# Indexer score matmuls interleaved inside the input-projection matmul groups, with their slots moved by one on all three compute engines

A Trainium2 kernel in raw Bass, reviewed for correctness before it was run.

## The reference

~~~python
import math
import jax, jax.numpy as jnp
from jax import lax
import numpy as np
D_MODEL = 1024
BATCH = 1
SEQ = 512
DEPTH = 2
N_MEM = 256
A_HEADS = 8
A_HEAD_DIM = 64
A_WIDTH = A_HEADS * A_HEAD_DIM
KV_RANK = 128
IDX_HEADS = 8
IDX_DIM = 32
TOPK_MAX = 256
Q_BLOCK = 128
POOL_WINDOWS = (2, 4, 8, 16)
N_POOL_GROUPS = 4
POOL_GROUP = 64
POOL_WIDTH = N_POOL_GROUPS * POOL_GROUP
C_HEADS = 4
C_HEAD_DIM = 64
C_WIDTH = C_HEADS * C_HEAD_DIM
N_BRANCH = 3
REL_BUCKETS = 32
REL_MAX_DIST = 128
D_FF = 2816
EPS = 1e-6
NEG = -1e30
IN_SPLITS = (A_WIDTH, KV_RANK, IDX_HEADS * IDX_DIM, IDX_DIM, IDX_HEADS,
             POOL_WIDTH, C_WIDTH, N_BRANCH * D_MODEL)
IN_WIDTH = sum(IN_SPLITS)
kernel_name = "hybrid_dsa_pool_memattn_macaron"
def _split_points(sizes):
    pts, acc = [], 0
    for s in sizes[:-1]:
        acc += s
        pts.append(acc)
    return pts
def rmsnorm(x, g):
    xf = x.astype(jnp.float32)
    y = xf * lax.rsqrt(jnp.mean(xf * xf, axis=-1, keepdims=True) + EPS)
    return (y * g.astype(jnp.float32)).astype(x.dtype)
def swiglu(x, w_in, w_out):
    a, b = jnp.split(x @ w_in, 2, axis=-1)
    return (jax.nn.silu(a) * b) @ w_out
def t5_bucket(dist):
    max_exact = REL_BUCKETS // 2
    n = jnp.maximum(dist, 0)
    nf = jnp.maximum(n, 1).astype(jnp.float32)
    large = max_exact + (jnp.log(nf / max_exact) / math.log(REL_MAX_DIST / max_exact)
                         * (REL_BUCKETS - max_exact)).astype(jnp.int32)
    large = jnp.minimum(large, REL_BUCKETS - 1)
    return jnp.where(n < max_exact, n, large)
def dsa_attention(q, c_kv, iq, ik, iw, w_uk, w_uv, rel_bias):
    B, S = q.shape[0], q.shape[1]
    k_sel = min(TOPK_MAX, S // 4)
    n_blk = S // Q_BLOCK
    q_lat = jnp.einsum('bshd,rhd->bshr', q, w_uk)
    key_pos = jnp.arange(S)
    scale = A_HEAD_DIM ** -0.5
    idx_scale = IDX_DIM ** -0.5
    w_scale = IDX_HEADS ** -0.5
    def block(i):
        start = i * Q_BLOCK
        qp = start + jnp.arange(Q_BLOCK)
        iq_b = lax.dynamic_slice_in_dim(iq, start, Q_BLOCK, axis=1)
        iw_b = lax.dynamic_slice_in_dim(iw, start, Q_BLOCK, axis=1)
        ql_b = lax.dynamic_slice_in_dim(q_lat, start, Q_BLOCK, axis=1)
        dots = jax.nn.relu(jnp.einsum('bqhd,bkd->bqhk', iq_b, ik) * idx_scale)
        score = jnp.einsum('bqh,bqhk->bqk', iw_b * w_scale, dots).astype(jnp.float32)
        causal = key_pos[None, :] <= qp[:, None]
        score = jnp.where(causal[None], score, -jnp.inf)
        _, idx = lax.top_k(score, k_sel)
        valid = idx <= qp[None, :, None]
        c_sel = jax.vmap(lambda c, j: c[j])(c_kv, idx)
        logits = jnp.einsum('bqhr,bqkr->bqhk', ql_b, c_sel).astype(jnp.float32) * scale
        bias = rel_bias[t5_bucket(qp[None, :, None] - idx)]
        logits = logits + jnp.transpose(bias, (0, 1, 3, 2)).astype(jnp.float32)
        logits = jnp.where(valid[:, :, None, :], logits, NEG)
        p = jax.nn.softmax(logits, axis=-1).astype(c_sel.dtype)
        o_lat = jnp.einsum('bqhk,bqkr->bqhr', p, c_sel)
        return jnp.einsum('bqhr,rhd->bqhd', o_lat, w_uv)
    out = lax.map(block, jnp.arange(n_blk))
    return jnp.moveaxis(out, 0, 1).reshape(B, S, A_WIDTH)
def pool_mixer(z, w_pool, pool_scale):
    B, S, C = z.shape
    zf = z.astype(jnp.float32)
    cs = jnp.cumsum(zf, axis=1)
    wmax = max(POOL_WINDOWS)
    cs_pad = jnp.pad(cs, ((0, 0), (wmax, 0), (0, 0)))
    pos = jnp.arange(1, S + 1, dtype=jnp.float32)
    outs = []
    for g, w in enumerate(POOL_WINDOWS):
        lo, hi = g * POOL_GROUP, (g + 1) * POOL_GROUP
        win_sum = cs[:, :, lo:hi] - cs_pad[:, wmax - w: wmax - w + S, lo:hi]
        count = jnp.minimum(pos, float(w))[None, :, None]
        pooled = win_sum / count - zf[:, :, lo:hi]
        outs.append(jnp.einsum('bsc,cd->bsd', pooled.astype(z.dtype), w_pool[g]))
    return jnp.concatenate(outs, axis=-1) * pool_scale
def mem_attention(qc, mem_n, w_mem_kv):
    B, S = qc.shape[0], qc.shape[1]
    M = mem_n.shape[1]
    k, v = jnp.split(mem_n @ w_mem_kv, 2, axis=-1)
    q = qc.reshape(B, S, C_HEADS, C_HEAD_DIM)
    k = k.reshape(B, M, C_HEADS, C_HEAD_DIM)
    v = v.reshape(B, M, C_HEADS, C_HEAD_DIM)
    logits = jnp.einsum('bshd,bmhd->bhsm', q, k).astype(jnp.float32) * C_HEAD_DIM ** -0.5
    p = jax.nn.softmax(logits, axis=-1).astype(v.dtype)
    return jnp.einsum('bhsm,bmhd->bshd', p, v).reshape(B, S, C_WIDTH)
def setup_inputs(seed: int = 0) -> dict:
    key = jax.random.key(seed)
    ks = jax.random.split(key, 24)
    f32 = jnp.float32
    L = DEPTH
    def nrm(k, shape, fan_in):
        return jax.random.normal(k, shape, f32) * fan_in ** -0.5
    def gain(k, shape):
        return 1.0 + 0.05 * jax.random.normal(k, shape, f32)
    return {
        "x": jax.random.normal(ks[0], (BATCH, SEQ, D_MODEL), f32),
        "mem": jax.random.normal(ks[1], (BATCH, N_MEM, D_MODEL), f32),
        "rel_bias": 0.5 * jax.random.normal(ks[2], (REL_BUCKETS, A_HEADS), f32),
        "ffn1_norm": gain(ks[3], (L, D_MODEL)),
        "ffn1_w_in": nrm(ks[4], (L, D_MODEL, 2 * D_FF), D_MODEL),
        "ffn1_w_out": nrm(ks[5], (L, D_FF, D_MODEL), D_FF),
        "mix_norm": gain(ks[6], (L, D_MODEL)),
        "w_in": nrm(ks[7], (L, D_MODEL, IN_WIDTH), D_MODEL),
        "kv_norm": gain(ks[8], (L, KV_RANK)),
        "w_uk": nrm(ks[9], (L, KV_RANK, A_HEADS, A_HEAD_DIM), KV_RANK),
        "w_uv": nrm(ks[10], (L, KV_RANK, A_HEADS, A_HEAD_DIM), KV_RANK),
        "w_pool": nrm(ks[11], (L, N_POOL_GROUPS, POOL_GROUP, POOL_GROUP), POOL_GROUP),
        "pool_scale": gain(ks[12], (L, POOL_WIDTH)),
        "mem_norm": gain(ks[13], (L, D_MODEL)),
        "w_mem_kv": nrm(ks[14], (L, D_MODEL, 2 * C_WIDTH), D_MODEL),
        "w_branch_a": nrm(ks[15], (L, A_WIDTH, D_MODEL), A_WIDTH),
        "w_branch_b": nrm(ks[16], (L, POOL_WIDTH, D_MODEL), POOL_WIDTH),
        "w_branch_c": nrm(ks[17], (L, C_WIDTH, D_MODEL), C_WIDTH),
        "w_out": nrm(ks[18], (L, D_MODEL, D_MODEL), D_MODEL),
        "ffn2_norm": gain(ks[19], (L, D_MODEL)),
        "ffn2_w_in": nrm(ks[20], (L, D_MODEL, 2 * D_FF), D_MODEL),
        "ffn2_w_out": nrm(ks[21], (L, D_FF, D_MODEL), D_FF),
        "final_norm": gain(ks[22], (D_MODEL,)),
    }
def reference(x, mem, rel_bias, ffn1_norm, ffn1_w_in, ffn1_w_out, mix_norm, w_in, kv_norm,
              w_uk, w_uv, w_pool, pool_scale, mem_norm, w_mem_kv, w_branch_a, w_branch_b,
              w_branch_c, w_out, ffn2_norm, ffn2_w_in, ffn2_w_out, final_norm):
    B, S, D = x.shape
    split_pts = _split_points(IN_SPLITS)
    h = x
    for l in range(DEPTH):
        h = h + 0.5 * swiglu(rmsnorm(h, ffn1_norm[l]), ffn1_w_in[l], ffn1_w_out[l])
        u = rmsnorm(h, mix_norm[l])
        q_a, c_kv, iq, ik, iw, z_pool, q_c, gate_pre = jnp.split(u @ w_in[l], split_pts, axis=-1)
        q_a = q_a.reshape(B, S, A_HEADS, A_HEAD_DIM)
        c_kv = rmsnorm(c_kv, kv_norm[l])
        iq = iq.reshape(B, S, IDX_HEADS, IDX_DIM)
        y_a = dsa_attention(q_a, c_kv, iq, ik, iw, w_uk[l], w_uv[l], rel_bias)
        y_b = pool_mixer(z_pool, w_pool[l], pool_scale[l])
        y_c = mem_attention(q_c, rmsnorm(mem, mem_norm[l]), w_mem_kv[l])
        g = jax.nn.sigmoid(gate_pre).reshape(B, S, N_BRANCH, D)
        merged = (g[:, :, 0] * (y_a @ w_branch_a[l])
                  + g[:, :, 1] * (y_b @ w_branch_b[l])
                  + g[:, :, 2] * (y_c @ w_branch_c[l]))
        h = h + merged @ w_out[l]
        h = h + 0.5 * swiglu(rmsnorm(h, ffn2_norm[l]), ffn2_w_in[l], ffn2_w_out[l])
    return rmsnorm(h, final_norm)
_drawn_inputs = setup_inputs
def setup_inputs(seed=0):
    import zlib
    import numpy as np
    out = dict(_drawn_inputs(seed))
    spreads = {}
    factors = {'kv_norm': 4.947, 'mem_norm': 8.0}
    for name, (base, spread) in spreads.items():
        noise = np.random.default_rng([zlib.crc32(name.encode()), seed]).standard_normal(out[name].shape)
        drawn = base * np.exp(spread * noise) if base else spread * noise
        out[name] = __import__('jax').numpy.asarray(drawn.astype(out[name].dtype))
    for name, factor in factors.items():
        out[name] = (out[name] * factor).astype(out[name].dtype)
    return out
~~~

## The kernel before

This version passed the check below.

Parts that the change does not touch are left out, as marked.

~~~python
import math
from contextlib import ExitStack
import numpy as np
import concourse.bass as bass
from concourse import mybir
F32 = mybir.dt.float32
F32R = mybir.dt.float32r
ALU = mybir.AluOpType
ACT = mybir.ActivationFunctionType
AX = mybir.AxisListType
P = 128
D = 1024
T = 512
L = 2
M = 256
KD = D // P
QB = T // P
H = 8
HD = 64
R = 128
IH = 8
ID = 32
CH = 4
TOPK = 128
FF = 2816
FC = FF // P
BUCKETS = 32
MAXDIST = 128
EPS = 1e-6
NEG = -1e30
PICKED = -3e38
WINDOWS = (2, 4, 8, 16)
WMAX = max(WINDOWS)
RAW_SLOTS, SPLIT_SLOTS, BANKS = 4, 2, 4
HALF = (12, 10)
U_FFN = 2 * sum(HALF) + 2 * 16
C_FFN = 2 * sum(HALF) + 2 * 8
U_MEM, C_MEM = U_FFN, C_FFN
U_IN, C_IN = U_MEM + 4, C_MEM + 4
N_IN = 20
U_GBC, C_GBC = U_IN + N_IN, C_IN + N_IN
U_BA, C_BA = U_GBC + 3 * KD, C_GBC + 4 * KD
U_WO, C_WO = U_BA + KD, C_BA + KD
U_FFN2, C_FFN2 = U_WO + KD, C_WO + KD
UNITS, CHUNKS = U_FFN2 + U_FFN, C_FFN2 + C_FFN
assert UNITS % RAW_SLOTS == 0 and CHUNKS % BANKS == 0
G_MIX, G_FFN2, G_NEXT, G_MEM, G_KV, G_POOL = 0, 8, 16, 24, 32, 33
W_POOL, W_UK, W_UV, N_PAR = 35, 163, 675, 1187
K_ID, K_ONE, K_CAUSAL, K_COUNT, K_GAIN, N_CONST = 0, 128, 256, 384, 416, 424
N_SCORES = 3 * IH
NBIAS = 384
def attention_steps():
    s = [("C", qb, hp) for qb in range(QB) for hp in range(2)]
    s += [("Q", 0, 0), ("Q", 0, 1)]
    late = None
    for qb in range(QB):
        a = [("A", qb, h) for h in range(H)]
        if late:
            a.insert(2, late)
        at = a.index(("A", qb, 3))
        if qb + 1 < QB:
            a.insert(at + 1, ("Q", qb + 1, 0))
            a.append(("Q", qb + 1, 1))
        at = a.index(("A", qb, 3))
        a.insert(at + 4, ("U", qb, 0))
        late = ("U", qb, 1)
        if qb == 0:
            a += [("B", 0, 0), ("B", 1, 0)]
        s += a
    return s + [("N", 0, 0)] * 3 + [late]
STEPS = attention_steps()
SOFTMAX = [i for i, s in enumerate(STEPS) if s[0] in "AC"]
N_SOFT = len(SOFTMAX)
KIND_INDEX = [sum(1 for t in STEPS[:i] if t[0] == s[0]) for i, s in enumerate(STEPS)]
SCORE_SLOTS = range(5, 11)
FIRST_STEPS = 6
MID = 3
MEANS_AT = {("in", 11 + piece): piece for piece in range(5)}
def slot_plan():
    slots = [("in", i) for i in range(N_IN)]
    for f in range(KD):
        slots += [("in", N_IN + 2 * f), ("in", N_IN + 2 * f + 1), ("bc", f)]
    plan, at, scored = {}, 0, 0
    per_slot = N_SCORES // len(SCORE_SLOTS)
    for s in slots:
        scores, mid, end = [], [], []
        if s[0] == "in" and s[1] in SCORE_SLOTS:
            scores = list(range(scored, scored + per_slot))
            scored += per_slot
        if s[0] == "in" and s[1] >= FIRST_STEPS:
            mid = list(range(at, min(at + 1, len(STEPS))))
            at += len(mid)
        if s[0] == "bc" or s[1] >= FIRST_STEPS:
            end = list(range(at, min(at + 1, len(STEPS))))
            at += len(end)
        picks = (1, 2) if s[0] == "in" and s[1] >= SCORE_SLOTS.start + IH // per_slot else (0, int(s[0] == "bc"))
        if s in MEANS_AT:
            picks = (0, 1)
        plan[s] = (mid, end, scores, picks)
    assert scored == N_SCORES and at == len(STEPS)
    return slots, plan
SLOTS, PLAN = slot_plan()
S_USES = []
for _slot in SLOTS:
    _mid, _end, _scores, _ = PLAN[_slot]
    S_USES += [("step", i) for i in _mid] + [("score", i) for i in _scores] + [("step", i) for i in _end]
S_USES = [u for u in S_USES if u[0] == "score" or STEPS[u[1]][0] != "N"]
S_INDEX = {u: n for n, u in enumerate(S_USES)}
def head(n):
    return 2 * (n % 4) + n // 4
def bucket_of(n):
    exact = BUCKETS // 2
    nf = np.maximum(n, 1).astype(np.float32)
    large = exact + (np.log(nf / np.float32(exact)) / np.float32(math.log(MAXDIST / exact))
                     * np.float32(BUCKETS - exact)).astype(np.int32)
    return np.where(n < exact, n, np.minimum(large, BUCKETS - 1))
def constants():
    c = np.zeros((P, N_CONST), np.float32)
    c[:, K_ID:K_ID + P] = np.eye(P)
    c[:, K_ONE:K_ONE + P] = 1.0
    c[:, K_CAUSAL:K_CAUSAL + P] = np.where(np.arange(P)[None, :] <= np.arange(P)[:, None], 0.0, NEG)
    for g, w in enumerate(WINDOWS):
        rows = slice(64 * (g % 2), 64 * (g % 2) + 64)
        first = 1.0 / np.minimum(np.arange(1, WMAX + 1), w)
# ... lines 125 to 128 left out
def trunk(nc, xT, memT, wA, wB0, wB1, wM, wR, par, const, hot, rel, out, bias_rows):
    ctx = ExitStack()
    with ctx:
        def sb(name, shape, dt=F32, scope=ctx):
            return scope.enter_context(nc.sbuf_tensor(name, shape, dt))
        def sem(name):
            return ctx.enter_context(nc.semaphore(name))
# ... lines 136 to 204 left out
        bias_table = q[0:H, 2, 0:NBIAS]
        def masks(qb):
            return causal if qb == 0 else picks[qb][:, :]
        def gain(at, k):
            return pr[:, bass.ds(at + k, 1)]
        bank = [ctx.enter_context(nc.psum_tensor(f"bank{i}", [P, 512], F32)) for i in range(BANKS)]
        sbank = [ctx.enter_context(nc.psum_tensor(f"sbank{i}", [P, 512], F32)) for i in range(2)]
        tbank = ctx.enter_context(nc.psum_tensor("tbank", [P, 512], F32))
        obank = ctx.enter_context(nc.psum_tensor("obank", [P, 512], F32))
# ... lines 214 to 384 left out
        def _(pe):
            for _s in range(SPLIT_SLOTS):
                pe.sem_inc(unit_used, 1)
            pe.sem_inc(norm_var, 1)
            def take_unit(unit):
                pe.wait_ge(split_done, unit + 1 + RAW_SLOTS)
            def free_bank(chunk):
                pe.wait_ge(evacuated, chunk + 1)
            def exact(dst, w, tiles, hi, lo, first=True, last=True, before=None, within=None):
                for i, (t, k) in enumerate(tiles):
                    if before:
                        before(k)
                    a, b = wH[:, w, t * P:(t + 1) * P], wL[:, w, t * P:(t + 1) * P]
                    pe.matmul(dst, a, hi[:, k, :], start=first and i == 0, stop=False)
                    pe.matmul(dst, b, hi[:, k, :], start=False, stop=False)
                    mm = pe.matmul(dst, a, lo[:, k, :], start=False, stop=last and i == len(tiles) - 1)
                    if within and i == MID:
                        within()
                return mm
            def sum_rows(src, n, cols=T):
                pe.wait_ge(norm_var, n)
                pe.matmul(obank[:, 0:cols], ones, src, start=True, stop=True).then_inc(norm_sum, 1)
            pe.wait_ge(const_loaded, 16)
            pe.wait_ge(rel_loaded, 32)
            pe.matmul(sbank[0][0:H, 0:NBIAS], rel_sb, q[0:BUCKETS, 0, 0:NBIAS], start=True, stop=True
                      ).then_inc(bias_full, 1)
            with pe.Fori(0, L) as l:
                def ffn(unit, chunk, u_from, hid_from, ssq_count, norm_n):
                    def hidden(j, u, c, first):
                        for i in range(4):
                            n, m = l * UNITS + j * 4 + (u + i), l * CHUNKS + j * 4 + (c + i)
                            take_unit(n)
                            free_bank(m)
                            ready = None
                            if first and i == 0:
                                def ready(k):
                                    pe.wait_ge(u_ready, l * 24 + (u_from + k + 1))
                            exact(bank[i][:, :], i % 2, [(k, k) for k in range(KD)], u0H, u0L,
                                  before=ready).then_inc(unit_used, 1)
                            if first and i == 0:
                                pe.wait_ge(ssq_added, l * 24 + ssq_count)
                                sum_rows(ssq[:, :], l * 5 + norm_n)
                    def outs(u, c, n_hid, hid):
                        half = n_hid // 2
                        with pe.Fori(0, 2) as j:
                            for i in range(4):
                                free_bank(l * CHUNKS + j * 4 + (c + i))
                                for part_ in range(2):
# ... lines 433 to 438 left out
                                    exact(bank[i][:, :], part_, tiles, hidH, hidL, first=part_ == 0,
                                          last=part_ == 1, before=ready).then_inc(unit_used, 1)
                    hidden(0, unit, chunk, True)
                    with pe.Fori(1, HALF[0] // 2) as j:
# ... lines 443 to 451 left out
                for i in range(4):
# ... lines 453 to 463 left out
                    else:
                        if i == 2:
                            free_bank(l * CHUNKS + (C_MEM + 3))
                        for mb in range(2):
                            rows = slice(mb * P, (mb + 1) * P)
                            for t in range(4):
# ... lines 470 to 474 left out
                                mm = pe.matmul(dst, mem_lo[:, k, rows], a, start=False, stop=k == KD - 1)
                    mm.then_inc(unit_used, 1)
                    if i == 0:
                        pe.wait_ge(ssq_added, l * 24 + 16)
                        sum_rows(ssq[:, :], l * 5 + 3)
                def s_bank_free(use):
# ... lines 481 to 487 left out
                    return n % 2, {"A": lambda: (logits_read, l * 32 + at),
# ... lines 489 to 491 left out
                                   "B": lambda: (yb_ready, l * 2 + at)}[step]()
                def score(s):
                    qb, hd = 1 + s // IH, s % IH
                    width = P * (qb + 1)
# ... lines 496 to 503 left out
                    pe.matmul(dst[:, 0:width], iq_stack[0:3 * ID, hd, (qb - 1) * P:qb * P],
                              ik_stack[0:3 * ID, 0:width], start=True, stop=True).then_inc(s_full, 1)
                def logits(i):
                    kind, a, b = STEPS[i]
# ... lines 508 to 537 left out
                    elif kind == "U":
                        pe.wait_ge(olat_ready, l * 8 + (2 * a + b + 1))
                        for j in range(4):
                            hd = head(4 * b + j)
                            mm = pe.matmul(dst[64 * b:64 * b + 64, j * P:(j + 1) * P],
                                           pr[:, W_UV + HD * hd:W_UV + HD * hd + HD],
                                           olat[:, j * P:(j + 1) * P], start=True, stop=True)
                    mm.then_inc(s_full, 1)
                def turn(i):
                    kind, a, b = STEPS[i]
# ... lines 548 to 558 left out
                def values(i):
# ... lines 560 to 577 left out
                                pe.wait_ge(yc_ready, l * 8 + 8)
                        region = slice((b % 4) * P, (b % 4) * P + P)
                        for kb in range(a + 1):
                            mm = pe.matmul(obank[:, region], c_tok[:, kb, :],
                                           pt[:, m % 2, kb * P:(kb + 1) * P], start=kb == 0, stop=kb == a)
                    mm.then_inc(v_full, 1)
                def step(i):
                    if i >= 3 and i - 3 in SOFTMAX:
                        values(i - 3)
                    if i >= 2 and i - 2 in SOFTMAX:
                        turn(i - 2)
                    logits(i)
                for at in SLOTS:
                    kind, i = at
                    mid, end, scores, _ = PLAN[at]
                    if kind == "in":
                        off = i if i < N_IN else N_IN + 3 * ((i - N_IN) // 2) + (i - N_IN) % 2
                        cof = i if i < N_IN else N_IN + 4 * ((i - N_IN) // 2) + (i - N_IN) % 2
                        take_unit(l * UNITS + (U_IN + off))
                        free_bank(l * CHUNKS + (C_IN + cof))
                        ready = None
                        if i == 0:
                            def ready(k):
                                pe.wait_ge(u_ready, l * 24 + (8 + k + 1))
                        exact(bank[(C_IN + cof) % BANKS][:, :], (U_IN + off) % 2,
                              [(k, k) for k in range(KD)], u1H, u1L, before=ready,
                              within=(lambda: step(mid[0])) if mid else None).then_inc(unit_used, 1)
                    else:
                        take_unit(l * UNITS + (U_GBC + 3 * i + 2))
                        w = (U_GBC + 3 * i + 2) % 2
                        c = C_GBC + 4 * i + 2
                        free_bank(l * CHUNKS + (c + 1))
                        if i == 0:
                            pe.wait_ge(yb_ready, l * 2 + 2)
                            pe.wait_ge(yc_ready, l * 8 + 8)
                        exact(bank[c % BANKS][:, :], w, [(0, 4), (1, 5)], yH, yL)
                        exact(bank[(c + 1) % BANKS][:, :], w, [(2, 6), (3, 7)], yH, yL).then_inc(unit_used, 1)
                    if at == ("in", 2):
                        apart(pe, (ik_ready, l * 3 + 3))
                        for qb in range(QB):
                            mm = pe.transpose(tbank[:, qb * IH:(qb + 1) * IH], iwT[:, qb * P:(qb + 1) * P],
                                              cst[0:8, K_ID:K_ID + 8])
                        mm.then_inc(iw_full, 1)
                        pe.wait_ge(ckv_squared, l + 1)
                        sum_rows(ckv_sq, l * 5 + 4)
                    if at == ("in", 5):
                        pe.wait_ge(ckv_ready, l + 1)
                        pe.wait_ge(iw_ready, l + 1)
                        for kb in range(QB):
                            mm = pe.transpose(tbank[:, kb * P:(kb + 1) * P], ckv[:, kb * P:(kb + 1) * P], ident)
                        mm.then_inc(c_full, 1)
                    for s in scores:
                        score(s)
                    for i in end:
                        step(i)
                for f in range(KD):
                    take_unit(l * UNITS + (U_BA + f))
                    free_bank(l * CHUNKS + (C_BA + f))
                    if f == 0:
                        pe.wait_ge(ya_ready, l * 8 + 8)
                    exact(bank[(C_BA + f) % BANKS][:, :], (U_BA + f) % 2, [(k, k) for k in range(4)],
                          yH, yL).then_inc(unit_used, 1)
                for f in range(KD):
                    take_unit(l * UNITS + (U_WO + f))
                    free_bank(l * CHUNKS + (C_WO + f))
                    ready = None
                    if f == 0:
                        def ready(k):
                            pe.wait_ge(merged_ready, l * KD + (k + 1))
                    exact(bank[(C_WO + f) % BANKS][:, :], (U_WO + f) % 2, [(k, k) for k in range(KD)],
                          u1H, u1L, before=ready).then_inc(unit_used, 1)
                ffn(U_FFN2, C_FFN2, 16, sum(HALF), 24, 5)
            pe.wait_ge(ssq_added, L * 24 + 8)
            sum_rows(ssq[:, :], L * 5 + 1)
        @block.scalar
        def _(act):
# ... lines 654 to 657 left out
            def produce(l, k, n, g, hi):
                act.activation(hi[:, k, :], h[:, k, :], ACT.Copy, scale=g).then_inc(u_high, 1)
                act.wait_ge(ssq_added, n)
                act.activation(sq[:, :], h[:, k, :], ACT.Square).then_inc(squared, 1)
# ... lines 662 to 664 left out
            for k in range(KD):
                if k % 2 == 0:
                    act.wait_ge(x_loaded[k // 2], 16)
                act.activation(u0H[:, k, :], h[:, k, :], ACT.Copy,
                               scale=cst[:, K_GAIN + k:K_GAIN + k + 1]).then_inc(u_high, 1)
                if k:
                    act.wait_ge(ssq_added, k)
# ... lines 672 to 674 left out
            act.wait_ge(bias_full, 1)
            act.activation(bias_table, sbank[0][0:H, 0:NBIAS], ACT.Copy).then_inc(bias_copied, 1)
            act.wait_ge(bias_copied, 1)
            act.dma_start(bias_rows, bass.AP(tensor=bias_table.tensor, offset=bias_table.offset,
# ... lines 679 to 683 left out
            with act.Fori(0, L) as l:
# ... lines 685 to 704 left out
                def last_half(chunk, n_from, g, hi):
                    with act.Fori(0, KD) as k:
                        apart(act, (evacuated, chunk_at(l, chunk + 52) + k))
                        kk = bass.ds(k, 1)
                        row = lambda t: t[:, kk, :].rearrange("p a t -> p (a t)")
                        act.activation(row(hi), row(h), ACT.Copy, scale=gain(g, k)).then_inc(u_high, 1)
                        apart(act, (ssq_added, l * 24 + k + n_from))
                        act.activation(sq[:, :], row(h), ACT.Square).then_inc(squared, 1)
                ffn(0, 0, 1, u1H, G_MIX, 8)
                act.wait_ge(mem_normed, l + 1)
                for k in range(KD):
                    act.activation(mem_hi[:, k, :], mem[:, k, :], ACT.Copy,
                                   scale=pr[:, G_MEM + k:G_MEM + k + 1]).then_inc(mem_high, 1)
                last_half(0, 8, G_MIX, u1H)
                root(l * 5 + 3, tb[:, :], ta[:, :])
                def exps(i):
# ... lines 721 to 742 left out
                    elif kind == "Q":
                        act.wait_ge(s_full, l * len(S_USES) + (n + 1))
                        act.activation(qlat[:, 4 * b:4 * b + 4, :].rearrange("p a t -> p (a t)"), src[:, :],
                                       ACT.Copy, scale=HD ** -0.5).then_inc(qlat_ready, 1)
                    elif kind == "U":
                        act.wait_ge(s_full, l * len(S_USES) + (n + 1))
                        rows = slice(64 * b, 64 * b + 64)
                        act.activation(yH[rows, 0:4, a * P:(a + 1) * P],
                                       src[rows, :].rearrange("p (a t) -> p a t", t=P),
                                       ACT.Copy).then_inc(ya_high, 1)
                    elif kind == "B":
                        act.wait_ge(s_full, l * len(S_USES) + (n + 1))
                        act.activation(yH[:, 4 + a, :], src[:, :], ACT.Copy,
                                       scale=pr[:, G_POOL + a:G_POOL + a + 1]).then_inc(yb_high, 1)
                def normalise(i):
                    kind, a, b = STEPS[i]
# ... lines 759 to 765 left out
                def take_turned(i):
# ... lines 767 to 770 left out
                    if m >= 2:
                        act.wait_ge(v_full, l * N_SOFT + (m - 1))
                    act.activation(pt[:, m % 2, 0:width], tbank[:, 0:width], ACT.Copy).then_inc(pt_ready, 1)
                def take_values(i):
                    kind, a, b = STEPS[i]
# ... lines 776 to 781 left out
                                       ACT.Copy).then_inc(yc_high, 1)
                    elif b % 4 == 3:
                        act.wait_ge(v_full, l * N_SOFT + (m + 1))
                        act.activation(olat, obank[:, :], ACT.Copy).then_inc(olat_ready, 1)
                def step(i):
                    if i >= 3 and i - 3 in SOFTMAX:
                        take_values(i - 3)
                    if i >= 2 and i - 2 in SOFTMAX:
                        take_turned(i - 2)
                    exps(i)
                    if i in SOFTMAX:
                        normalise(i)
                for at in SLOTS:
                    kind, i = at
                    mid, end, scores, _ = PLAN[at]
                    for n in mid:
                        step(n)
                    if at == ("in", 0):
                        act.wait_ge(evacuated, chunk_at(l, C_IN))
                        for g in range(2):
                            act.activation(ik_stack[ID * g:ID * g + ID, :], misc[0:ID, :], ACT.Copy
                                           ).then_inc(ik_ready, 1)
                        act.activation(iwT, misc[ID:ID + IH, :], ACT.Copy).then_inc(ik_ready, 1)
                    if at == ("in", 1):
                        act.wait_ge(evacuated, chunk_at(l, C_IN + 1))
                        act.activation(ckv_sq, ckv[:, :], ACT.Square).then_inc(ckv_squared, 1)
                    if at == ("in", 3):
                        root(l * 5 + 4, tb[:, :], ta[:, :])
                        act.preload_act_table_set("natural_log_exp_and_others")
                        act.wait_ge(evacuated, chunk_at(l, C_IN + 3))
                        act.activation(iqH[:, :, :], iq[:, :, P:T], ACT.Copy).then_inc(iq_high, 1)
                        act.wait_ge(iq_high, l + 1)
                        for j in range(4):
                            act.activation(iq_stack[0:ID, j::4, :], iqH[ID * j:ID * j + ID, :, :], ACT.Copy
                                           ).then_inc(iq_stacked, 1)
                    if at == ("in", 5):
                        act.wait_ge(c_full, l + 1)
                        act.activation(c_tok.rearrange("p b r -> p (b r)"), tbank[:, :], ACT.Copy
                                       ).then_inc(c_ready, 1)
                    if kind == "in" and i >= N_IN:
                        cof = N_IN + 4 * ((i - N_IN) // 2) + (i - N_IN) % 2
                        g = gate_bc[:, i % 2, :]
                        act.wait_ge(evacuated, chunk_at(l, C_IN + cof))
                        own.done(act.activation(g, g, ACT.Exp, scale=-1.0))
                        own.wait()
                        own.done(act.activation(g, g, ACT.Ln, bias=cst[:, K_ONE:K_ONE + 1]))
                        own.wait()
                        act.activation(g, g, ACT.Exp, scale=-1.0).then_inc(gate_exp, 1)
                    for s in scores:
                        qb = 1 + s // IH
                        width = P * (qb + 1)
                        n = S_INDEX[("score", s)]
                        act.wait_ge(s_full, l * len(S_USES) + (n + 1))
                        if s >= 2:
                            act.wait_ge(score_added, l * N_SCORES + (s - 1))
                        act.activation(relu[:, s % 2, 0:width], sbank[n % 2][:, 0:width], ACT.Relu,
                                       scale=ID ** -0.5).then_inc(relu_ready, 1)
                    for n in end:
                        step(n)
                for f in range(KD):
                    act.activation(gate_a[:, f, :], gate_a[:, f, :], ACT.Sigmoid).then_inc(gate_ready, 1)
                for f in range(KD):
                    act.wait_ge(merged_sum, l * KD + (f + 1))
                    act.activation(u1H[:, f, :], (tb, sg)[0][:, :], ACT.Copy).then_inc(merged_high, 1)
                for k in range(KD):
                    act.wait_ge(evacuated, chunk_at(l, C_WO + k))
                    act.activation(u0H[:, k, :], h[:, k, :], ACT.Copy,
                                   scale=pr[:, G_FFN2 + k:G_FFN2 + k + 1]).then_inc(u_high, 1)
                    act.wait_ge(ssq_added, l * 24 + (16 + k))
                    act.activation(sq[:, :], h[:, k, :], ACT.Square).then_inc(squared, 1)
# ... lines 852 to 856 left out
        def _(dve):
            own = Steps(dve, vector_step)
            for _b in range(BANKS):
                dve.sem_inc(evacuated, 1)
            def inverse_rms(n, dst, count, width, v, s):
                v, s = v[:, 0:width], s[:, 0:width]
                dve.wait_ge(norm_sum, n)
                dve.tensor_scalar(v, obank[:, 0:width], 1.0 / count, EPS, ALU.mult, ALU.add).then_inc(norm_var, 1)
                dve.wait_ge(norm_root, n)
                own.done(dve.reciprocal(dst, s))
# ... lines 867 to 889 left out
            with dve.Fori(0, L) as l:
                def ffn(unit, chunk, hid_from, norm_n):
                    def hidden(j, u, c, hid):
                        for i in range(2):
                            n = l * 44 + j * 2 + (hid + i + 1)
                            dve.wait_ge(unit_used, unit_at(l, u + 2 * i) + j * 4)
                            dve.tensor_tensor(ta[:, :], bank[2 * i][:, :], rms[:, :], ALU.mult).then_inc(evacuated, 1)
                            dve.wait_ge(unit_used, unit_at(l, u + 2 * i + 1) + j * 4)
                            dve.tensor_tensor(tb[:, :], bank[2 * i + 1][:, :], rms[:, :], ALU.mult
                                              ).then_inc(evacuated, 1)
# ... lines 900 to 922 left out
                    with dve.Fori(0, 2) as j:
                        for i in range(4):
                            dve.wait_ge(unit_used, unit_at(l, unit + 24 + 2 * i + 1) + j * 8)
                            row = h[:, bass.ds(j * 4 + i, 1), :].rearrange("p a t -> p (a t)")
                            dve.scalar_tensor_tensor(row, bank[i][:, :], 0.5, row, ALU.mult, ALU.add
# ... lines 928 to 934 left out
                    own.done(dve.memset(ssq[:, :], 0.0))
                def finish_h(k, ps, c, scale, n, g, hi, lo):
                    row = (lambda t: t[:, k, :]) if isinstance(k, int) else (
                        lambda t: t[:, bass.ds(k, 1), :].rearrange("p a t -> p (a t)"))
                    dve.scalar_tensor_tensor(row(h), ps, scale, row(h), ALU.mult, ALU.add).then_inc(evacuated, 1)
                    dve.wait_ge(evacuated, c)
                    dve.wait_ge(u_high, n)
# ... lines 942 to 946 left out
                def last_half(unit, chunk, n_from, g, hi, lo):
                    own.restart()
                    with dve.Fori(0, 2) as j:
                        for i in range(4):
                            dve.wait_ge(unit_used, unit_at(l, unit + 60 + 2 * i + 1) + j * 8)
                            finish_h(j * 4 + i, bank[i][:, :], chunk_at(l, chunk + 52 + i) + j * 4, 0.5,
                                     l * 24 + j * 4 + (n_from + i + 1), g, hi, lo)
                ffn(0, 0, 0, 1)
                dve.wait_ge(mem_loaded, l * 16 + 16)
                dve.wait_ge(unit_used, unit_at(l, 59))
                for k in range(KD):
                    ins = dve.tensor_tensor(mem[:, k, :], mem[:, k, :], mem_rms[:, :], ALU.mult)
# ... lines 959 to 969 left out
                def mem_kv(i):
                    dve.wait_ge(unit_used, unit_at(l, U_MEM + (i if i < 2 else 3)))
                    dst = kc[:, i, :] if i < 2 else vc[:, i - 2, :]
                    dve.tensor_copy(dst, bank[i][:, 0:M]).then_inc(evacuated, 1)
# ... lines 974 to 991 left out
                def pick_rounds(n):
                    for _r in range(n):
                        if rounds_done[0] < (QB - 1) * (TOPK // 8):
                            pick_round()
                def add_score(s):
                    qb, hd = 1 + s // IH, s % IH
                    width = P * (qb + 1)
                    dve.wait_ge(relu_ready, l * N_SCORES + (s + 1))
                    w = iw[:, qb, hd:hd + 1]
                    if hd == 0:
                        dve.tensor_scalar(picks[qb][:, :], relu[:, s % 2, 0:width], w, None, ALU.mult
                                          ).then_inc(score_added, 1)
                    else:
                        dve.wait_ge(score_added, l * N_SCORES + s)
                        dve.scalar_tensor_tensor(picks[qb][:, :], relu[:, s % 2, 0:width], w, picks[qb][:, :],
                                                 ALU.mult, ALU.add).then_inc(score_added, 1)
                    if hd == IH - 1:
                        dve.wait_ge(score_added, l * N_SCORES + (s + 1))
                        last = picks[qb][:, qb * P:(qb + 1) * P]
                        own.done(dve.tensor_tensor(last, last, causal, ALU.add))
# ... lines 1012 to 1037 left out
                def logits(i):
# ... lines 1039 to 1043 left out
                    if kind == "A":
# ... lines 1045 to 1050 left out
                        read = l * 32 + (KIND_INDEX[i] + 1)
                        dve.wait_ge(s_full, l * len(S_USES) + (n + 1))
                        if m >= 3:
                            dve.wait_ge(t_full, l * N_SOFT + (m - 2))
# ... lines 1055 to 1068 left out
                    elif kind == "C":
                        m = SOFTMAX.index(i)
                        dve.wait_ge(s_full, l * len(S_USES) + (n + 1))
                        dve.tensor_reduce(nmax[:, m % 4, :], src[:, :].rearrange("p (a t) -> p a t", a=2), AX.X,
                                          ALU.max, negate=True).then_inc(logit_max, 1)
# ... lines 1074 to 1090 left out
                def low_values(i):
                    kind, a, b = STEPS[i]
                    m = SOFTMAX.index(i)
                    if kind == "C":
                        dve.wait_ge(yc_high, l * 8 + (m + 1))
                        rows = slice(64 * b, 64 * b + 64)
                        dve.tensor_tensor(yL[rows, 6:8, a * P:(a + 1) * P],
                                          obank[rows, 0:2 * P].rearrange("p (a t) -> p a t", t=P),
                                          yH[rows, 6:8, a * P:(a + 1) * P].bitcast(F32), ALU.subtract
                                          ).then_inc(yc_ready, 1)
                def step(i, n_picks):
                    logits(i)
                    if i >= 3 and i - 3 in SOFTMAX:
                        low_values(i - 3)
                    pick_rounds(min(n_picks, 1))
                    if i in SOFTMAX:
                        invert(i)
                    pick_rounds(n_picks - 1)
                for at in SLOTS:
                    kind, i = at
                    mid, end, scores, n_picks = PLAN[at]
                    for n in mid:
                        step(n, n_picks[0])
                    if kind == "in":
                        off = i if i < N_IN else N_IN + 3 * ((i - N_IN) // 2) + (i - N_IN) % 2
                        cof = i if i < N_IN else N_IN + 4 * ((i - N_IN) // 2) + (i - N_IN) % 2
                        src = bank[(C_IN + cof) % BANKS][:, :]
                        dve.wait_ge(unit_used, unit_at(l, U_IN + off))
                        if i == 0:
                            dve.tensor_tensor(misc[0:40, :], src[0:40, :], rms[0:40, :], ALU.mult
                                              ).then_inc(evacuated, 1)
                        elif 4 <= i < 6:
                            dve.scalar_tensor_tensor(qc[:, i - 4, :], src, HD ** -0.5, rms[:, :], ALU.mult,
                                                     ALU.mult).then_inc(evacuated, 1)
                        else:
                            dst = (ckv[:, :] if i == 1 else iq[:, i - 2, :] if i < 4 else q[:, i - 6, :] if i < 10
# ... lines 1127 to 1129 left out
                    else:
                        dve.wait_ge(unit_used, unit_at(l, U_GBC + 3 * i + 2))
                        c = C_GBC + 4 * i + 2
                        dve.wait_ge(gate_exp, l * 16 + (2 * i + 2))
# ... lines 1134 to 1140 left out
                    if at == ("in", 3):
                        dve.wait_ge(ik_ready, l * 3 + 3)
                        dve.tensor_tensor(ik_stack[2 * ID:3 * ID, :], misc[0:ID, :], ik_stack[0:ID, :].bitcast(F32),
                                          ALU.subtract).then_inc(ik_low, 1)
                        dve.wait_ge(ik_low, l + 1)
                        dve.wait_ge(iw_full, l + 1)
                        dve.tensor_scalar(iw[:, :, :].rearrange("p a b -> p (a b)"), tbank[:, 0:QB * IH],
                                          IH ** -0.5, None, ALU.mult).then_inc(iw_ready, 1)
                        dve.wait_ge(iw_ready, l + 1)
                        dve.wait_ge(ik_ready, l * 3 + 3)
                        inverse_rms(l * 5 + 4, ckv_rms, R, T, ta, tb)
                        dve.scalar_tensor_tensor(ckv[:, :], ckv[:, :], pr[:, G_KV:G_KV + 1], ckv_rms,
                                                 ALU.mult, ALU.mult).then_inc(ckv_ready, 1)
                        dve.wait_ge(iq_high, l + 1)
                        for j in range(4):
                            rows = slice(ID * j, ID * j + ID)
                            dve.tensor_tensor(iq_stack[ID:2 * ID, j::4, :], iq[rows, :, P:T],
                                              iqH[rows, :, :].bitcast(F32), ALU.subtract).then_inc(iq_low, 1)
                            dve.tensor_copy(iq_stack[2 * ID:3 * ID, j::4, :], iqH[rows, :, :]).then_inc(iq_low, 1)
                    for s in scores:
                        add_score(s)
                    for n in end:
                        step(n, n_picks[1])
                    if at in MEANS_AT:
                        window_means(MEANS_AT[at])
                def merged_low(f):
                    dve.wait_ge(merged_high, l * KD + (f + 1))
                    dve.tensor_tensor(u1L[:, f, :], tb[:, :], u1H[:, f, :].bitcast(F32), ALU.subtract
                                      ).then_inc(merged_ready, 1)
                for f in range(KD):
                    dve.wait_ge(unit_used, unit_at(l, U_BA + f))
                    if f:
                        dve.wait_ge(merged_sum, l * KD + f)
# ... lines 1174 to 1184 left out
                for k in range(KD):
                    dve.wait_ge(unit_used, unit_at(l, U_WO + k))
                    finish_h(k, bank[(C_WO + k) % BANKS][:, :], chunk_at(l, C_WO + k), 1.0,
                             l * 24 + (16 + k + 1), G_FFN2, u0H, u0L)
# ... lines 1189 to 1236 left out
def kernel(**inputs):
# ... lines 1238 to 1241 left out
    args = [nc.dram_tensor(n, v.shape, F32, kind="ExternalInput").ap() for n, v in arrays.items()]
    out = nc.dram_tensor("outT", (P, KD, T), F32, kind="ExternalOutput").ap()
    bias_rows = nc.dram_tensor("bias_rows", (H, P, NBIAS), F32, kind="Internal").ap()
# ... lines 1245 to 1248 left out
~~~

## The change

The 24 small indexer-score matmuls used to run in a burst after a slot's projection matmuls, which left the tensor engine waiting for the two score banks to be drained. The change spreads each slot's four scores through the projection group: two after tile 1, the attention step after tile 3, and two after tile 6, so projection work covers the drain time. The score slots move from 5–10 to 6–11. The bank-use list `S_USES`, the scalar engine's relus and the vector engine's score accumulation are put in the same new order.

~~~diff
--- before.py
+++ after.py
@@ -71,9 +71,10 @@
 STEPS = attention_steps()
 SOFTMAX = [i for i, s in enumerate(STEPS) if s[0] in "AC"]
 N_SOFT = len(SOFTMAX)
 KIND_INDEX = [sum(1 for t in STEPS[:i] if t[0] == s[0]) for i, s in enumerate(STEPS)]
-SCORE_SLOTS = range(5, 11)
+SCORE_SLOTS = range(6, 12)
+SCORES_AFTER = (1, 6)
 FIRST_STEPS = 6
 MID = 3
 MEANS_AT = {("in", 11 + piece): piece for piece in range(5)}
 def slot_plan():
@@ -102,9 +103,10 @@
 SLOTS, PLAN = slot_plan()
 S_USES = []
 for _slot in SLOTS:
     _mid, _end, _scores, _ = PLAN[_slot]
-    S_USES += [("step", i) for i in _mid] + [("score", i) for i in _scores] + [("step", i) for i in _end]
+    S_USES += [("score", i) for i in _scores[0:2]] + [("step", i) for i in _mid]
+    S_USES += [("score", i) for i in _scores[2:4]] + [("step", i) for i in _end]
 S_USES = [u for u in S_USES if u[0] == "score" or STEPS[u[1]][0] != "N"]
 S_INDEX = {u: n for n, u in enumerate(S_USES)}
 def head(n):
     return 2 * (n % 4) + n // 4
@@ -397,10 +399,10 @@
                     a, b = wH[:, w, t * P:(t + 1) * P], wL[:, w, t * P:(t + 1) * P]
                     pe.matmul(dst, a, hi[:, k, :], start=first and i == 0, stop=False)
                     pe.matmul(dst, b, hi[:, k, :], start=False, stop=False)
                     mm = pe.matmul(dst, a, lo[:, k, :], start=False, stop=last and i == len(tiles) - 1)
-                    if within and i == MID:
-                        within()
+                    if within and i in within:
+                        within[i]()
                 return mm
             def sum_rows(src, n, cols=T):
                 pe.wait_ge(norm_var, n)
                 pe.matmul(obank[:, 0:cols], ones, src, start=True, stop=True).then_inc(norm_sum, 1)
@@ -586,8 +588,13 @@
                         values(i - 3)
                     if i >= 2 and i - 2 in SOFTMAX:
                         turn(i - 2)
                     logits(i)
+                def small_steps(mid, scores):
+                    within = {MID: lambda: [step(i) for i in mid]}
+                    for j, tile in enumerate(SCORES_AFTER):
+                        within[tile] = lambda j=j: [score(s) for s in scores[2 * j:2 * j + 2]]
+                    return within
                 for at in SLOTS:
                     kind, i = at
                     mid, end, scores, _ = PLAN[at]
                     if kind == "in":
@@ -600,9 +607,9 @@
                             def ready(k):
                                 pe.wait_ge(u_ready, l * 24 + (8 + k + 1))
                         exact(bank[(C_IN + cof) % BANKS][:, :], (U_IN + off) % 2,
                               [(k, k) for k in range(KD)], u1H, u1L, before=ready,
-                              within=(lambda: step(mid[0])) if mid else None).then_inc(unit_used, 1)
+                              within=small_steps(mid, scores)).then_inc(unit_used, 1)
                     else:
                         take_unit(l * UNITS + (U_GBC + 3 * i + 2))
                         w = (U_GBC + 3 * i + 2) % 2
                         c = C_GBC + 4 * i + 2
@@ -625,10 +632,8 @@
                         pe.wait_ge(iw_ready, l + 1)
                         for kb in range(QB):
                             mm = pe.transpose(tbank[:, kb * P:(kb + 1) * P], ckv[:, kb * P:(kb + 1) * P], ident)
                         mm.then_inc(c_full, 1)
-                    for s in scores:
-                        score(s)
                     for i in end:
                         step(i)
                 for f in range(KD):
                     take_unit(l * UNITS + (U_BA + f))
@@ -790,13 +795,25 @@
                         take_turned(i - 2)
                     exps(i)
                     if i in SOFTMAX:
                         normalise(i)
+                def relus(scores):
+                    for s in scores:
+                        qb = 1 + s // IH
+                        width = P * (qb + 1)
+                        n = S_INDEX[("score", s)]
+                        act.wait_ge(s_full, l * len(S_USES) + (n + 1))
+                        if s >= 2:
+                            act.wait_ge(score_added, l * N_SCORES + (s - 1))
+                        act.activation(relu[:, s % 2, 0:width], sbank[n % 2][:, 0:width], ACT.Relu,
+                                       scale=ID ** -0.5).then_inc(relu_ready, 1)
                 for at in SLOTS:
                     kind, i = at
                     mid, end, scores, _ = PLAN[at]
+                    relus(scores[0:2])
                     for n in mid:
                         step(n)
+                    relus(scores[2:4])
                     if at == ("in", 0):
                         act.wait_ge(evacuated, chunk_at(l, C_IN))
                         for g in range(2):
                             act.activation(ik_stack[ID * g:ID * g + ID, :], misc[0:ID, :], ACT.Copy
@@ -826,17 +843,8 @@
                         own.wait()
                         own.done(act.activation(g, g, ACT.Ln, bias=cst[:, K_ONE:K_ONE + 1]))
                         own.wait()
                         act.activation(g, g, ACT.Exp, scale=-1.0).then_inc(gate_exp, 1)
-                    for s in scores:
-                        qb = 1 + s // IH
-                        width = P * (qb + 1)
-                        n = S_INDEX[("score", s)]
-                        act.wait_ge(s_full, l * len(S_USES) + (n + 1))
-                        if s >= 2:
-                            act.wait_ge(score_added, l * N_SCORES + (s - 1))
-                        act.activation(relu[:, s % 2, 0:width], sbank[n % 2][:, 0:width], ACT.Relu,
-                                       scale=ID ** -0.5).then_inc(relu_ready, 1)
                     for n in end:
                         step(n)
                 for f in range(KD):
                     act.activation(gate_a[:, f, :], gate_a[:, f, :], ACT.Sigmoid).then_inc(gate_ready, 1)
@@ -1108,10 +1116,14 @@
                     pick_rounds(n_picks - 1)
                 for at in SLOTS:
                     kind, i = at
                     mid, end, scores, n_picks = PLAN[at]
+                    for n in scores[0:2]:
+                        add_score(n)
                     for n in mid:
                         step(n, n_picks[0])
+                    for n in scores[2:4]:
+                        add_score(n)
                     if kind == "in":
                         off = i if i < N_IN else N_IN + 3 * ((i - N_IN) // 2) + (i - N_IN) % 2
                         cof = i if i < N_IN else N_IN + 4 * ((i - N_IN) // 2) + (i - N_IN) % 2
                         src = bank[(C_IN + cof) % BANKS][:, :]
@@ -1156,10 +1168,8 @@
                             rows = slice(ID * j, ID * j + ID)
                             dve.tensor_tensor(iq_stack[ID:2 * ID, j::4, :], iq[rows, :, P:T],
                                               iqH[rows, :, :].bitcast(F32), ALU.subtract).then_inc(iq_low, 1)
                             dve.tensor_copy(iq_stack[2 * ID:3 * ID, j::4, :], iqH[rows, :, :]).then_inc(iq_low, 1)
-                    for s in scores:
-                        add_score(s)
                     for n in end:
                         step(n, n_picks[1])
                     if at in MEANS_AT:
                         window_means(MEANS_AT[at])
~~~

## The check

The check is the build for the chip, then a run in the instruction-level simulator with its race detector on. The run must end, and the outputs must be finite and agree with the reference within bounds. The ways it can end:

A. it passes
B. a data race: two accesses to the same memory (SBUF, PSUM or DRAM) that nothing orders, a PSUM bank conflict among them
C. a semaphore race: a wait that different increments can meet, or an increment or clear that is not ordered with a wait and can change what the wait sees
D. deadlock or hang: instructions wait on each other for ever, whether the build finds the cycle, the simulator stops, or the run times out
E. NaN or inf turns up in an output or on the way
F. wrong values: finite, but they differ from the reference by more than the check allows
G. a read of memory that was never written or still holds another tile's data, or an access out of bounds
H. the build refuses the kernel: no space, an operand or instruction that the hardware rules do not allow, or a check of the builder such as low-precision accumulation
I. the chip stops the program with an error

## The review, before the run

**Order of the shared score banks (the main risk).** `sbank[n % 2]` and every `s_full` wait depend on `S_INDEX`, so four orders must agree.
- PE fires `within` at tiles 1, 3 and 6, giving scores[0:2], mid, scores[2:4]; the end step follows after `exact`.
- `S_USES` lists the same order.
- ACT runs `relus(scores[0:2])`, mid, `relus(scores[2:4])`, end.
- DVE runs the same order, with its bank evacuation before the end step.

`per_slot` is 24/6 = 4, so the two slices cover every score. `in` slots without scores or a mid step get lambdas over empty lists.

**Reuse of a score bank.** Use n waits for the reader of use n-2. Slot 6 holds s0, s1, step0, s2, s3, step1.
- step0 waits for the relu of s0, s2 for s1, s3 for step0, and step1 for s2. All of these come earlier on every engine.
- The first two uses are still s0 and s1, and there are still 24 + 58 = 82 uses, so the carry into the next layer is unchanged.
- The new mix is slot 11, which holds s20, s21, step10 (A), s22, s23, step11 (A). s21 follows step9 (Q). s23 follows step10 and takes the existing "A" entry `(logits_read, l * 32 + at)`, which DVE satisfies in its mid step before it needs s22.

**Deadlock.**
- PE can now stall inside a projection group, but `free_bank` looks four chunks back. DVE can finish the mid step and both score pairs without that slot's `unit_used`.
- ACT's relu of s waits for `score_added` ≥ s-1. For s22 that is the add of s20, done before DVE's mid step; for s23 it is the add of s21, also before it.
- PE's tile-6 scores wait only for s21's relu and the mid step's reader. No cycle appears.

**Inputs of the scores.** `iq_stack`, `ik_stack` and `iw` are finished in slot 3. The first score is now later, at slot 6. ACT still copies `c_tok` out of `tbank` before its first relu.

**Relu buffer.** Two slots are used, and the `score_added` wait is carried over unchanged. DVE accumulates in order with `dve.wait_ge(score_added, l * N_SCORES + s)`.

**Top-k deadlines.** `picks` depends on `SCORE_SLOTS.start`, so rounds now start at slot 8. The scores of query block 1 (s0–s7) end in slot 7.
- Slots 8–10 give 9 rounds and slots 11–15 give 5 more, making 14. Round 16 falls in slot 16's end step, step 21. A(1,0) is step 23 in slot 17.
- Round 32 falls at the end of in21. A(2,0) is step 35 in in23.
- Round 48 falls in the mid step of in26. A(3,0) is step 47 in bc3.
- The scores of blocks 2 and 3 end in slots 9 and 11, before round 17.

All 48 rounds still fit, with three fewer in hand.

**Accumulation group.** Score matmuls inside the projection group target `sbank`, not `bank`. The Trainium skill's PSUM page says a first matmul clears bits only in its own bank and quadrants, so the open group is safe. The mid step already relied on this. `exact` still returns the last tile's `mm`, so `unit_used` marks completion of the projection.

**Aliased SBUF.** Before the evacuation of slot k, DVE has added 4(k-5) scores in both versions. Projection outputs and the window means therefore meet the same score progress. What is new is that steps 9 and 10 run before s22 and s23. Step 8 already wrote half of `qlat` before s20 in the old order.

**Least trust.** Step 10 now precedes s22 and s23. A hidden view that shares A-step storage with `iq_stack`, `ik_stack` or `relu`, or a hidden load that waits for the last score, would break there. Nothing shown suggests either.

**Numerics.** Operands and the order of each sum are unchanged.

Chances: A 0.87, B 0.04, C 0.01, D 0.03, E 0.01, F 0.02, G 0.01, H 0.01, I 0.00.

Forecast: A

## The result

The version passed the check.

## Which parts matter

Each of these was run through the same check:

- the change without its part at lines 797 to 838 (from `for n in mid:`) of the kernel before: deadlocked ("DeadlockException: Deadlock detected! / simulate(): machine quiescent with 14 timeline(s) still parked — deadlock: /   core 0 I-1097: parked on SemWait { wait: SyncWait { sync_type: semaphore, id: 114, ant_name: Some("unit_used"), wait_mode: sem_ge_reg, wait_value: None, wait_reg: Some("Pool_tmp_1093") }, receive_overhead_ns: 35 }")

## Why

The check passed. The one run with a part left out shows one part that the change cannot do without: the scalar engine's new order.

**One order on all engines.** `sbank[n % 2]` and the `s_full` waits both come from `S_INDEX`, so the list, PE, ACT and DVE's steps must agree.
- The list has `_scores[0:2]`, then mid, then `_scores[2:4]`, then end.
- PE follows it through `SCORES_AFTER = (1, 6)` around `MID = 3`, with the end step after `exact`.
- ACT follows it with `relus(scores[0:2])`, `step(n)` and `relus(scores[2:4])`.
- DVE follows it with `add_score` in the same two places.

**The run without the ACT part.** With lines 797 to 838 of the old kernel kept, ACT runs slot 6's mid step first and all four relus after it. In code order in slot 6:
- ACT has step 0, then relu 0.
- PE has scores 0 and 1 (uses 0 and 1), then step 0 (use 2, in `sbank[0]` again), then the rest of the projection and its `unit_used` increment.
- DVE has `add_score(0)`, then step 0.

DVE waits at `dve.wait_ge(relu_ready, l * N_SCORES + (s + 1))` for relu 0, which ACT reaches only after step 0. ACT's step 0 needs step 0's logits or DVE's maximum of them. PE's step 0 in turn needs `sbank[0]`, which relu 0 must free. This closes the cycle.

The first wait in ACT's `exps` for a "C" step and the score entry of `s_bank_free` are in omitted lines, so these two links are inferred. The parked wait that the tool printed is on `unit_used`, with register `Pool_tmp_1093`. It fits a later victim: PE's increment comes after the place where PE stalls.

**Why the full change has no such cycle.** Relu 0 comes first in ACT's slot 6 and needs only `s_full` for use 0. Each use n from 2 on needs the reader of use n-2, and use n-2 comes earlier on every engine. In slot 11, where scores meet A steps, relu 22 waits for `score_added` at 24l + 21. That is the add of score 20, which DVE runs before its mid step.

**Open accumulation group.** The scores run while a projection group is open in `bank`, but they write `sbank`. `exact` still returns the last tile's `mm`, so `unit_used` still means that the projection is done. A score in the projection's own bank with `start=True` would have cleared that group's bits (not run).

**Deadline of the top-k rounds.** Rounds now start in slot 8. By count, round 16 falls in step 21 and A(1,0) is step 23. Round 32 falls at the end of in21, before A(2,0) in in23. Round 48 falls in the mid step of in26, before A(3,0) in bc3. A later start would cut into this margin (not run).

**Not settled.** No run leaves out the PE, DVE, `S_USES` or `SCORE_SLOTS` part alone. Whether slots 5–10 would also have worked with the new interleaving is open. So is whether the kernel became faster.

## On a chip

The simulator pass says nothing about speed, so the aim of hiding the score drains behind projection work still has to be timed on a chip. Correct values there rest on the same semaphores that the race detector checked. The Trainium skill's page on PSUM says that access to one bank and quadrant by two engines at the same time raises an error and can give wrong data, so the `sbank` hand-offs must hold under the chip's timing too.

## The review in hindsight

The forecast was right. The deciding step was the first one: "`sbank[n % 2]` and every `s_full` wait depend on `S_INDEX`, so four orders must agree", followed by a list of the four orders. The run without the ACT part shows that this was the right place to look first: with ACT alone in the old order the kernel deadlocked. The deadlock paragraph then closed slot 11 with real `score_added` values instead of relying on the matching orders alone, and the top-k deadlines were counted through to all 48 rounds.

One statement is narrower than the code. "What is new is that steps 9 and 10 run before s22 and s23" is true, but step 9 now also precedes s20 and s21: it is slot 10's end step, and those scores moved to slot 11. The hidden-alias worry should have covered all four scores, and s18 and s19 too, which now follow step 8. It does not change the forecast.

## What to carry to other kernels

When engines share alternating banks through one numbered list of uses, reordering the uses means reordering the list and the code of every engine whose own uses change order together; here, leaving the scalar engine in the old order deadlocked the kernel. Write out each engine's order for every slot where the mix of work changes, and check that each use waits only on readers that come earlier on every engine. The parked wait that a deadlock report prints may be only a victim: look for the earlier wait that keeps its increment from being reached.
